# A change to a kernel

A Trainium2 kernel in Tile for eight cores. Each change is traced through the code before it is run; then its result is given, and at the end why.

## The inputs

From the reference program:

~~~python
D_MODEL = 1024
BATCH = 1
SEQ = 512
DEPTH = 2
CHUNK = 64
EPS = 1e-6
N_EVEN = (DEPTH + 1) // 2
N_ODD = DEPTH // 2
A_WIDTH = 512
A_BLOCKS = 8
A_BLOCK = A_WIDTH // A_BLOCKS
CONV_WIDTH = 4
RG_C = 8.0
B_HEADS = 8
B_HEAD_DIM = 64
B_WIDTH = B_HEADS * B_HEAD_DIM
LEFT_CHUNKS = 8
BAND = LEFT_CHUNKS + 1
REL_CLIP = 256
AB_IN = 2 * A_WIDTH + 3 * B_WIDTH
AB_MIX = A_WIDTH + B_WIDTH
C_HEADS = 8
C_DK = 128
C_DV = 128
C_WIDTH = C_HEADS * C_DK
C_IN = 2 * C_HEADS * C_DK + 2 * C_HEADS * C_DV
N_GROUPS = 4
EXPERTS_PER_GROUP = 8
N_EXPERTS = N_GROUPS * EXPERTS_PER_GROUP
TOP_K = 2
D_EXPERT = 512
MOE_BLOCK = 128
kernel_name = "hybrid_rglru_chunkattn_hgrn2_hmoe"
_drawn_inputs = setup_float32
def setup_float32(seed: int = 0) -> dict:
    key = jax.random.key(0)
    ks = jax.random.split(key, 24)
    def nrm(k, shape, scale):
        return jax.random.normal(k, shape, jnp.float32) * scale
    u = jax.random.uniform(ks[11], (N_EVEN, A_WIDTH), jnp.float32, minval=0.9, maxval=0.999)
    log_a = jnp.log(u) / RG_C
    rg_lambda = log_a - jnp.log(-jnp.expm1(log_a))
    return {
        "x": nrm(ks[0], (BATCH, SEQ, D_MODEL), 1.0),
        "norm_mix_g": 1.0 + nrm(ks[1], (DEPTH, D_MODEL), 0.02),
        "norm_ffn_g": 1.0 + nrm(ks[2], (DEPTH, D_MODEL), 0.02),
        "norm_final_g": 1.0 + nrm(ks[3], (D_MODEL,), 0.02),
        "ab_w_in": nrm(ks[4], (N_EVEN, D_MODEL, AB_IN), D_MODEL ** -0.5),
        "ab_conv_w": nrm(ks[5], (N_EVEN, CONV_WIDTH, A_WIDTH), CONV_WIDTH ** -0.5),
        "ab_conv_b": nrm(ks[6], (N_EVEN, A_WIDTH), 0.01),
        "rg_w_a": nrm(ks[7], (N_EVEN, A_BLOCKS, A_BLOCK, A_BLOCK), A_BLOCK ** -0.5),
        "rg_b_a": nrm(ks[8], (N_EVEN, A_WIDTH), 0.01),
        "rg_w_x": nrm(ks[9], (N_EVEN, A_BLOCKS, A_BLOCK, A_BLOCK), A_BLOCK ** -0.5),
        "rg_b_x": nrm(ks[10], (N_EVEN, A_WIDTH), 0.01),
        "rg_lambda": rg_lambda,
        "attn_rel_bias": nrm(ks[12], (N_EVEN, B_HEADS, 2 * REL_CLIP + 1), 0.1),
        "ab_w_out": nrm(ks[13], (N_EVEN, AB_MIX, D_MODEL), AB_MIX ** -0.5),
        "c_w_in": nrm(ks[14], (N_ODD, D_MODEL, C_IN), D_MODEL ** -0.5),
        "c_lb_logits": nrm(ks[15], (N_ODD + 1, C_WIDTH), 0.5),
        "c_norm_g": 1.0 + nrm(ks[16], (N_ODD, C_HEADS * C_DV), 0.02),
        "c_w_out": nrm(ks[17], (N_ODD, C_HEADS * C_DV, D_MODEL), (C_HEADS * C_DV) ** -0.5),
        "moe_router_group": nrm(ks[18], (DEPTH, D_MODEL, N_GROUPS), D_MODEL ** -0.5),
        "moe_router_expert": nrm(ks[19], (DEPTH, D_MODEL, N_EXPERTS), D_MODEL ** -0.5),
        "moe_w_gate": nrm(ks[20], (DEPTH, N_EXPERTS, D_MODEL, D_EXPERT), D_MODEL ** -0.5),
        "moe_w_up": nrm(ks[21], (DEPTH, N_EXPERTS, D_MODEL, D_EXPERT), D_MODEL ** -0.5),
        "moe_w_down": nrm(ks[22], (DEPTH, N_EXPERTS, D_EXPERT, D_MODEL), D_EXPERT ** -0.5),
    }
def setup_float32(seed=0):
    import zlib
    import numpy as np
    out = dict(_drawn_inputs(seed))
    spreads = {}
    factors = {'norm_final_g': 8.991, 'rg_b_a': 22.563, 'rg_b_x': 5.039, 'c_norm_g': 3.296}
    for name, (base, spread) in spreads.items():
        noise = np.random.default_rng([zlib.crc32(name.encode()), seed]).standard_normal(out[name].shape)
        drawn = base * np.exp(spread * noise) if base else spread * noise
        out[name] = __import__('jax').numpy.asarray(drawn.astype(out[name].dtype))
    for name, factor in factors.items():
        out[name] = (out[name] * factor).astype(out[name].dtype)
    return out
def setup_inputs():
    return {k: jnp.asarray(v).astype(jnp.bfloat16) for k, v in setup_float32(0).items()}
~~~

## The kernel

This version passes the check below. Parts that the changes do not touch are left out, as marked.

~~~python
import contextlib
import ml_dtypes
import numpy as np
import concourse.bass as bass
from concourse import mybir
from concourse.kernels.custom_comms import mesh
BF = mybir.dt.bfloat16
F32 = mybir.dt.float32
FR = mybir.dt.float32r
U8 = mybir.dt.uint8
I32 = mybir.dt.int32
ACT = mybir.ActivationFunctionType
OP = mybir.AluOpType
AX = mybir.AxisListType
G = [list(range(8))]
C8 = ("core_a", "core_b", "hbm")
CAP = 64
EPS = 1e-6
OVERFLOW = True
PACE = (2, 4, 0, 0)
def input_shard_spec():
    return {
        "ab_conv_w": (None, None, C8),
        "ab_conv_b": (None, C8),
        "rg_w_a": (None, C8, None, None),
        "rg_b_a": (None, C8),
        "rg_w_x": (None, C8, None, None),
        "rg_b_x": (None, C8),
        "rg_lambda": (None, C8),
        "attn_rel_bias": (None, C8, None),
        "ab_w_out": (None, None, C8),
        "c_lb_logits": (None, C8),
        "c_norm_g": (None, C8),
        "c_w_out": (None, None, C8),
        "moe_router_group": (None, C8, None),
        "moe_router_expert": (None, C8, None),
        "moe_w_gate": (None, C8, None, None),
        "moe_w_up": (None, C8, None, None),
        "moe_w_down": (None, C8, None, None),
    }
def const_table():
    p = np.arange(128)[:, None]
    f = np.arange(128)[None, :]
    ident = (p == f)
    anti = (p + f == 127)
    tri = (p < f)
    iota = np.broadcast_to(np.arange(1, CAP + 1)[None, :], (128, CAP))
    causal = (p <= f)
    tokpt = np.broadcast_to(np.stack([np.tile(p + 1, (1, 4)), np.broadcast_to(np.arange(4)[None, :], (128, 4))], axis=2).reshape(128, 8), (128, 8))
    return np.ascontiguousarray(np.concatenate([ident, anti, tri, causal, iota, tokpt], axis=1).astype(ml_dtypes.bfloat16))
def kernel(tc, ins, outs):
    with contextlib.ExitStack() as es:
        Kernel(tc, ins, outs, es).run()
class Kernel:
    def __init__(self, tc, ins, outs, es):
        self.tc, self.nc, self.ins, self.out = tc, tc.nc, ins, outs[0]
        self.cp = es.enter_context(tc.sbuf_pool(name="cp", bufs=1))
        self.wp = es.enter_context(tc.sbuf_pool(name="wp", bufs=4))
        self.ps = es.enter_context(tc.psum_pool(name="ps", bufs=8))
    fixed = None
    def bank(self, shape, dt=F32):
        if self.fixed:
            self.fixed.append(self.fixed.pop(0))
            b = self.fixed[0][:]
            n = int(np.prod(shape[1:]))
            b = (b if dt is F32 else b.bitcast(dt))[0:shape[0], 0:n]
            if len(shape) == 3:
                b = b.rearrange("p (a b) -> p a b", a=shape[1])
            if len(shape) == 4:
                b = b.rearrange("p (a b c) -> p a b c", a=shape[1], b=shape[2])
            return b
        return self.ps.tile(shape, dt, name="bank", tag="bank")
    @contextlib.contextmanager
    def exchange(self, *outs):
        with self.tc.collective(replica_groups=G, shared_outs=list(outs), sems=len(outs)) as cc:
            sems = list(cc.sems)
            def send(dst, src, **pattern):
                sem = sems.pop(0)
                inc = cc.remote_dma_broadcast_einops(dst, src, remote_sem=sem, **(pattern or {"repeat": "R p f -> S p R f"}))
                cc.wait_inc(sem, inc, acquire=[dst])
            yield send
    def table(self, name):
        return self.nc.scalar.preload_act_table_set(name)
    def after(self, inst, gate):
        info = mybir.DependencyInfo(mybir.DependencyClass.Sync, mybir.DependencyReason.DATA)
        self.tc.add_manual_dep(inst.ins, gate.ins.name, info, reason="pace")
    def run(self):
        with self.tc.manual_schedule(engines={mybir.EngineType.Activation}):
            self.body()
    def body(self):
        with self.stage("m0"):
            self.load_early()
            self.prep()
            mix = self.mixer0()
        with self.stage("e0"):
            h = self.moe(0, mix)
        with self.stage("m1"):
            mix = self.mixer1(h)
        with self.stage("e1"):
            self.moe(1, mix)
    @contextlib.contextmanager
    def stage(self, name):
        with self.tc.sbuf_pool(name=name, bufs=1, reuse_waits="tile") as self.sp:
            yield
    def load_early(self):
        nc, ins, cp, sp = self.nc, self.ins, self.cp, self.sp
        self.wif = sp.tile([128, 8, 320], FR, name="wif", tag="wif")
        self.xn = [sp.tile([128, 1024], BF, name="xn%d" % t, tag="x%d" % t) for t in range(4)]
        xv = ins["x"][0].rearrange("(t p) d -> p t d", p=128)
        tab = const_table()
        self.cb = cp.tile([128, tab.shape[1]], BF, name="cb")
# ... lines 112 to 114 left out
        self.rowsA = sp.tile([32, 128], BF, name="rowsA")
# ... lines 116 to 118 left out
        ext = sp.tile([1, 640], BF, name="ext")
# ... lines 120 to 123 left out
        self.wi = sp.tile([128, 8, 320], BF, name="wi", tag="wi")
# ... lines 125 to 133 left out
        self.wgb = sp.tile([64, 2, 64], BF, name="wgb")
# ... lines 135 to 137 left out
        extd = nc.dram_tensor("extd", [1, 640], BF)
        g.dma_start(out=extd[:, :], in_=ext[:])
        self.toep = sp.tile([128, 512], BF, name="toep")
        src = extd[0:1, 0:512]
        g.dma_start(out=self.toep[:], in_=bass.AP(src.tensor, src.offset, [[1, 128], [1, 512]]))
        self.rowsB = cp.tile([64, 128], BF, name="rowsB")
# ... lines 144 to 148 left out
        self.wr = cp.tile([128, 2, 36], BF, name="wr")
# ... lines 150 to 154 left out
        self.wo = [cp.tile([128, 8, 128], BF, name="wo%d" % l) for l in range(2)]
        self.wc = cp.tile([128, 8, 512], BF, name="wc")
        self.gfin = cp.tile([128, 128], BF, name="gfin")
# ... lines 158 to 166 left out
    def piece(self, dst, src):
        self.pieces.append((dst, src))
    def expert_pieces(self, l, es=(0, 1, 2, 3)):
        ins, wp = self.ins, self.wp
        for e in es:
            wg = wp.tile([128, 8, 512], BF, name="wg")
            wu = wp.tile([128, 8, 512], BF, name="wu")
            wd = wp.tile([128, 4, 1024], BF, name="wd")
            for w, name in ((wg, "moe_w_gate"), (wu, "moe_w_up"), (wd, "moe_w_down")):
                v = ins[name][l, e].rearrange("(k p) f -> p k f", p=128)
                n = v.shape[1] // 2
                for h in range(2):
                    self.piece(w[:, h * n:(h + 1) * n, :], v[:, h * n:(h + 1) * n, :])
            self.wexp.append((wg, wu, wd))
    def fetch(self, n, gate=None):
        for _ in range(min(n, len(self.pieces))):
            dst, src = self.pieces.pop(0)
            d = self.nc.sync.dma_start(out=dst, in_=src)
            if gate is not None:
                self.after(d, gate)
    def prep(self):
# ... lines 188 to 191 left out
        self.hGh = [cp.tile([128, 8, 256], BF, name="hGh%d" % h) for h in range(2)]
        self.mixG = cp.tile([128, 2, 8, 256], BF, name="mixG")
        self.lgG = [cp.tile([128, 8, 74], F32, name="lgG%d" % h) for h in range(2)]
        self.onesb = cp.tile([128, 128], BF, name="onesb")
        nc.vector.memset(self.onesb[:], 1.0)
        self.tokpt = cb[:, 512 + CAP:520 + CAP].rearrange("p (t a) -> p t a", a=2)
        self.iotok = cp.tile([128, 512], mybir.dt.float16, name="iotok")
        one = sp.tile([128, 1], F32, name="one")
        nc.gpsimd.memset(one[:], 1.0)
        nc.vector.tensor_tensor_scan(self.iotok[:], one[:].to_broadcast([128, 512]), one[:].to_broadcast([128, 512]), 0.0, OP.mult, OP.add)
        self.eps = cp.tile([128, 1], F32, name="eps")
        nc.vector.memset(self.eps[:], EPS)
        self.idf = cp.tile([128, 128], F32, name="idf")
        nc.gpsimd.tensor_copy(self.idf[:], self.idb)
        self.causal_i = cp.tile([128, 128], I32, name="ci")
        nc.gpsimd.tensor_copy(self.causal_i[:], cb[:, 384:512])
        self.va = sp.tile([128, 32], F32, name="va")
    def prep_gates(self):
        nc, sp, va = self.nc, self.sp, self.va
        t = sp.tile([64, 8], F32, name="lamt")
        v = nc.vector
        lam = va[0:64, 13:14]
        v.tensor_scalar(t[:, 0:1], lam, -1.0, None, OP.mult)
        v.tensor_tensor(t[:, 0:1], t[:, 0:1], lam, OP.min)
        nc.scalar.activation(t[:, 1:2], t[:, 0:1], ACT.Exp)
        v = nc.vector
        v.tensor_scalar(t[:, 2:3], t[:, 1:2], 1.0, None, OP.add)
        nc.scalar.activation(t[:, 3:4], t[:, 2:3], ACT.Ln)
        v.tensor_scalar(t[:, 4:5], t[:, 2:3], -1.0, None, OP.add)
        v.tensor_scalar(t[:, 5:6], t[:, 4:5], 0.0, None, OP.is_equal)
        v.tensor_tensor(t[:, 3:4], t[:, 3:4], t[:, 5:6], OP.add)
        v.tensor_tensor(t[:, 4:5], t[:, 4:5], t[:, 5:6], OP.add)
        v.reciprocal(t[:, 4:5], t[:, 4:5])
        v.tensor_tensor(t[:, 3:4], t[:, 3:4], t[:, 4:5], OP.mult)
        v.tensor_tensor(t[:, 3:4], t[:, 3:4], t[:, 1:2], OP.mult)
        v.tensor_scalar(t[:, 6:7], lam, 0.0, None, OP.min)
        v.tensor_tensor(t[:, 6:7], t[:, 6:7], t[:, 3:4], OP.subtract)
        self.c8 = sp.tile([64, 2], F32, name="c8")
        v.tensor_scalar(self.c8[:, 0:1], t[:, 6:7], 4.0, None, OP.mult)
        v.tensor_scalar(self.c8[:, 1:2], t[:, 6:7], -4.0, None, OP.mult)
        self.hb = sp.tile([128, 1], F32, name="hb")
        v.tensor_scalar(self.hb[:], va[:, 14:15], 0.5, None, OP.mult)
        self.dconv = sp.tile([64, 4, 2, 64], FR, name="dconv")
        for j in range(4):
            v.tensor_scalar(self.dconv[:, j], self.idf[0:64, 0:64].unsqueeze(1).to_broadcast([64, 2, 64]), va[0:64, 8 + j:9 + j], None, OP.mult)
        self.wgr = sp.tile([64, 128], FR, name="wgr")
        v.tensor_copy(self.wgr[:], self.wgb[:].rearrange("p a b -> p (a b)"))
    def prep_late(self):
# ... lines 240 to 242 left out
        vec = cp.tile([128, 64], F32, name="vec")
        self.vec = vec
        nc.vector.tensor_copy(vec[:], pv[:])
        self.wrf = cp.tile([128, 2, 36], F32, name="wrf")
        for l in range(2):
            nc.vector.tensor_scalar(self.wrf[:, l, :], self.wr[:, l, :], vec[:, bass.ds(self.vpid + 8 * l, 1)], None, OP.mult)
        lt = cp.tile([128, 8], F32, name="lbt")
# ... lines 250 to 258 left out
        self.gmix = cp.tile([128, 1], F32, name="gmix")
        nc.vector.tensor_copy(self.gmix[:], vec[:, bass.ds(self.vpid + 16, 1)])
    def rstd_of(self, ss, n, name):
        nc = self.nc
        o = self.cp.tile([128, n], F32, name="rstd_" + name)
        nc.scalar.activation(o[:], ss, ACT.Ln, scale=1.0 / 1024, bias=self.eps[:])
        nc.scalar.activation(o[:], o[:], ACT.Exp, scale=-0.5)
        return o
    def warm(self, n, gate=None):
        pw = self.bank([128, 480])
        for _ in range(n):
            i = self.nc.tensor.matmul(pw[:], lhsT=self.idb, rhs=self.cb[:, 0:480], start=True, stop=True)
            if gate is not None:
                info = mybir.DependencyInfo(mybir.DependencyClass.NoSync, mybir.DependencyReason.DATA)
                self.tc.add_manual_dep(i.ins, gate.ins.name, info, reason="order")
    def bcast_rows(self, rstd):
        nc, sp = self.nc, self.sp
        hl = sp.tile([128, 2, 4], BF, name="rhl")
# ... lines 277 to 283 left out
        rb = sp.tile([128, 512], F32, name="rb")
        nc.scalar.copy(rb[:], pb[:])
        return rb
    def mixer0(self):
        nc, sp, va = self.nc, self.sp, self.va
        ss = sp.tile([128, 4], F32, name="ss0")
        junk = sp.tile([128, 1024], BF, name="junk", tag="junk")
        xT = sp.tile([128, 8, 512], FR, name="xT")
        for t in range(4):
            nc.scalar.activation(junk[:], self.xn[t][:], ACT.Square, accum_out=ss[:, t:t + 1])
            for h in range(2):
# ... lines 295 to 301 left out
                else:
                    nc.vector.tensor_copy(o, pt[:])
        self.warm(15)
        pv = self.bank([128, 32], BF)
        nc.tensor.transpose(pv[:], self.rowsA[:], self.idb[0:32, 0:32])
# ... lines 307 to 318 left out
        for k in range(8):
            nc.tensor.matmul(zB[:], lhsT=wi[:, k, 128:256], rhs=xT[:, k, :], start=k == 0, stop=k == 7)
        self.prep_gates()
        self.fetch(16)
        xa = sp.tile([64, 515], FR, name="xa", tag="xa")
        nc.gpsimd.memset(xa[:, 0:3].bitcast(F32), 0.0)
        nc.vector.tensor_tensor(xa[:, 3:515], zA[0:64, :], rb[0:64, :], OP.mult)
        self.table("gelu_apprx_tanh_and_others")
        ga = sp.tile([64, 512], F32, name="ga", tag="ga")
        nc.vector.tensor_tensor(ga[:], zA[64:128, :], rb[64:128, :], OP.mult)
        gel = sp.tile([64, 512], F32, name="gel")
        nc.scalar.activation(gel[:], ga[:], ACT.Gelu_apprx_tanh)
        pc = self.bank([128, 512])
        for j in range(4):
# ... lines 333 to 335 left out
        qT = sp.tile([64, 512], FR, name="qT", tag="x0")
        kT = sp.tile([64, 512], FR, name="kT", tag="x1")
        nc.vector.scalar_tensor_tensor(qT[:], zB[0:64, :], 0.125, rb[0:64, :], OP.mult, OP.mult)
        nc.vector.tensor_tensor(kT[:], zB[64:128, :], rb[64:128, :], OP.mult)
        xc = sp.tile([128, 512], FR, name="xc", tag="x2")
# ... lines 341 to 344 left out
        th = sp.tile([128, 512], F32, name="th", tag="x3")
        nc.scalar.activation(th[:], pr[:], ACT.Tanh, scale=0.5, bias=self.hb[:])
        tt = sp.tile([64, 512], F32, name="ttanh", tag="ttanh")
        nc.scalar.activation(tt[:], th[0:64, :], ACT.Tanh, scale=self.c8[:, 1:2], bias=self.c8[:, 1:2])
        self.table("natural_log_exp_and_others")
        td = sp.tile([128, 128], BF, name="td")
# ... lines 351 to 353 left out
        vT = sp.tile([64, 512], BF, name="vT", tag="junk")
# ... lines 355 to 358 left out
        v = sp.tile([128, 4, 64], BF, name="v")
        nc.vector.tensor_copy(v[:], pvt[:])
        pSs = []
        for t in range(4):
            L = (t + 1) * 128
# ... lines 364 to 369 left out
        a = sp.tile([64, 512], F32, name="a")
        l1 = sp.tile([64, 512], F32, name="l1", tag="wif")
        l2 = sp.tile([64, 512], F32, name="l2", tag="junk")
        ix = sp.tile([64, 512], F32, name="ix", tag="xa")
        hs = sp.tile([64, 512], F32, name="hs", tag="ga")
        mix = [self.cp.tile([128, 256], BF, name="mix%d" % h) for h in range(2)]
        P = sp.tile([128, 4, 512], BF, name="P", tag="wi")
        mx = sp.tile([128, 4, 4], F32, name="mx")
        py = self.bank([128, 512])
        for t in range(4):
            nc.vector.tensor_reduce(mx[:, t, 0:1], pSs[t][:, 0:(t + 1) * 128], AX.X, OP.max, negate=True)
        def exp_of(t):
            L = (t + 1) * 128
            nc.scalar.activation(P[:, t, 0:L], pSs[t][:, 0:L], ACT.Exp, bias=mx[:, t, 0:1], accum_out=mx[:, t, 1:2])
        def attend(t):
            L = (t + 1) * 128
            nc.vector.reciprocal(mx[:, t, 2:3], mx[:, t, 1:2])
            nc.vector.tensor_scalar(P[:, t, 0:L], P[:, t, 0:L], mx[:, t, 2:3], None, OP.mult)
            pT = self.bank([128, 4, 128], BF)
            for k in range(t + 1):
                nc.tensor.transpose(pT[:, k, :], P[:, t, k * 128:(k + 1) * 128], self.idb)
            PT = sp.tile([128, 4, 128], BF, name="PT", bufs=2)
            nc.vector.tensor_copy(PT[:, 0:t + 1, :], pT[:, 0:t + 1, :])
            for k in range(t + 1):
                self.last_mm = nc.tensor.matmul(py[64:128, t * 128:L], lhsT=v[:, k, :], rhs=PT[:, k, :], start=k == 0, stop=k == t)
# ... lines 395 to 418 left out
        xres = self.cp.tile([128, 512], F32, name="xres", tag="xres")
        nc.gpsimd.tensor_copy(xres[:].unsqueeze(1), xT[:].bitcast(F32)[:, bass.ds(nc.gpsimd.partition_id(), 1), :])
        return mix, xres
    def moe(self, l, arg):
        nc, tc, cp, sp = self.nc, self.tc, self.cp, self.sp
        last = l == 1
# ... lines 425 to 427 left out
        hT = cp.tile([128, 512], F32, name="hT", tag="hT")
        mixG = [self.mixG[:, h] for h in range(2)]
        sq = cp.tile([128, 512], BF, name="sq")
        lgG, hGh, rstd = self.lgG, self.hGh, []
        lt = cp.tile([128, 4, 37], F32, name="lt")
        lgs = [cp.tile([128, 74], F32, name="lgs%d" % h) for h in range(2)]
        hb = [cp.tile([128, 2, 128], BF, name="hb%d" % h) for h in range(2)]
        hn = cp.tile([128, 512], F32, name="hn32", tag="xres") if last else None
        PEV = {mybir.EngineType.PE, mybir.EngineType.DVE}
        with self.exchange(*mixG) as send:
            for h in range(2):
                send(mixG[h], mix[h][:])
        self.warm(9, self.last_mm)
        with tc.manual_schedule(engines=PEV), self.exchange(lgG[0][:], lgG[1][:], hGh[0][:], hGh[1][:]) as send:
            for h in range(2):
                sl = slice(h * 256, h * 256 + 256)
                for r in range(8):
                    i = nc.tensor.matmul(hp[h][:], lhsT=self.wo[l][:, r, :], rhs=mixG[h][:, r, :], start=r == 0, stop=r == 7)
                    if h == 0 and r == 0:
                        self.fetch(1, i)
                nc.vector.tensor_tensor(hT[:, sl], hp[h][:], res[:, sl], OP.add)
                lg = self.bank([128, 2, 37])
                nc.scalar.activation(sq[:, sl], hT[:, sl], ACT.Square)
                for t in range(2):
                    s2 = slice(h * 256 + t * 128, h * 256 + t * 128 + 128)
                    nc.tensor.matmul(lg[:, t, 0:36], lhsT=hT[:, s2], rhs=self.wrf[:, l, :], start=True, stop=True)
                for t in range(2):
                    s2 = slice(h * 256 + t * 128, h * 256 + t * 128 + 128)
                    nc.tensor.matmul(lg[:, t, 36:37], lhsT=sq[:, s2], rhs=self.onesb[:, 0:1], start=True, stop=True)
                nc.vector.tensor_copy(lgs[h][:], lg[:].rearrange("p t c -> p (t c)"))
                send(lgG[h][:], lgs[h][:])
            pn = self.bank([128, 512])
            for t in range(4):
                s2 = slice(t * 128, t * 128 + 128)
                nc.tensor.transpose(pn[:, s2], hT[:, s2], self.idf[:])
            self.warm(14)
            for h in range(2):
                nc.vector.tensor_reduce(lt[:, 2 * h:2 * h + 2, :].rearrange("p t c -> p (t c)"), lgG[h][:].rearrange("p r c -> p c r"), AX.X, OP.add)
                rs = self.rstd_of(lt[:, 2 * h:2 * h + 2, 36], 2, "m%d" % h)
                rstd.append(rs)
                for t in range(2):
                    nc.scalar.activation(hb[h][:, t, :], pn[:, h * 256 + t * 128:h * 256 + t * 128 + 128], ACT.Copy, scale=rs[:, t:t + 1])
                send(hGh[h][:], hb[h][:].rearrange("p t d -> p (t d)"))
            if last:
                nc.scalar.copy(hn[:], pn[:])
        s4 = sp.tile([128, 4, 8], F32, name="s4")
        col = lambda j: s4[:, :, j:j + 1]
        gl = lt[:, :, 0:4]
        nc.vector.tensor_reduce(col(0), gl, AX.X, OP.max)
        g4 = sp.tile([128, 4, 4], F32, name="g4")
        nc.vector.tensor_tensor(g4[:], gl, col(0).to_broadcast([128, 4, 4]), OP.subtract)
        oh = sp.tile([128, 4, 4], F32, name="oh")
        nc.vector.tensor_scalar(oh[:], g4[:], 0.0, -1e30, OP.is_lt, OP.mult)
        el = sp.tile([128, 4, 32], F32, name="el")
# ... lines 482 to 485 left out
        o1 = sp.tile([128, 4, 32], F32, name="o1")
        nc.vector.tensor_tensor(o1[:], el[:], col(2).to_broadcast([128, 4, 32]), OP.is_equal)
        nc.vector.scalar_tensor_tensor(el[:].rearrange("p t e -> p (t e)"), o1[:].rearrange("p t e -> p (t e)"), -2e30,
                                       el[:].rearrange("p t e -> p (t e)"), OP.mult, OP.add)
        nc.vector.tensor_reduce(col(3), el[:], AX.X, OP.max)
        o2 = sp.tile([128, 4, 32], F32, name="o2")
        nc.vector.tensor_tensor(o2[:], el[:], col(3).to_broadcast([128, 4, 32]), OP.is_equal)
        mine = bass.ds(self.vpid * 4, 4)
        A = sp.tile([128, 4, 4], BF, name="A")
        nc.vector.tensor_tensor(A[:], o1[:, :, mine], o2[:, :, mine], OP.add)
        order = self.es2.enter_context(tc.manual_schedule(engines={mybir.EngineType.PE}))
        pp = self.bank([128, 4, 4])
        nc.tensor.matmul(pp[:], lhsT=self.tri, rhs=A[:], start=True, stop=False, skip_group_check=True)
        for j in range(1, 4):
            nc.tensor.matmul(pp[:, j:4, :], lhsT=self.onesb[:], rhs=A[:, 0:4 - j, :], start=False, stop=j == 3, skip_group_check=True)
        self.warm(3)
        pos = sp.tile([128, 4, 4], F32, name="pos")
        i = nc.vector.scalar_tensor_tensor(pos[:], pp[:], 1.0, A[:], OP.add, OP.mult)
        self.fetch(3, i)
        S = self.slots(pos, hGh)
        tiG = cp.tile([128, 8, 2], F32, name="tiG")
        tail = {}
        def tokens():
            tail["ti"], i = self.slot_tokens(S)
            self.fetch(30 if last else 6, i)
            with self.exchange(tiG[:]) as send:
                send(tiG[:], tail["ti"][:])
        xg = self.dispatch(l, S, hGh, tokens)
        for h in range(2):
            nc.vector.tensor_tensor(g4[:, 2 * h:2 * h + 2, :], g4[:, 2 * h:2 * h + 2, :], rstd[h][:].unsqueeze(2).to_broadcast([128, 2, 4]), OP.mult)
        nc.scalar.activation(g4[:], g4[:], ACT.Exp)
        nc.vector.tensor_reduce(col(1), g4[:], AX.X, OP.add)
        nc.vector.tensor_tensor(col(4), col(3), col(2), OP.subtract)
        for h in range(2):
            nc.vector.tensor_tensor(s4[:, 2 * h:2 * h + 2, 4:5], s4[:, 2 * h:2 * h + 2, 4:5], rstd[h][:].unsqueeze(2), OP.mult)
        nc.scalar.activation(col(4), col(4), ACT.Exp)
        nc.vector.scalar_tensor_tensor(col(5), col(4), 1.0, col(1), OP.add, OP.mult)
        nc.vector.reciprocal(col(5), col(5))
        nc.vector.tensor_tensor(col(6), col(4), col(5), OP.mult)
        gt = sp.tile([128, 2, 4, 4], F32, name="gt")
# ... lines 526 to 528 left out
        ghl = sp.tile([128, 4, 8], BF, name="ghl")
        nc.vector.tensor_copy(ghl[:, :, 0:4], gt[:, 0])
        nc.vector.tensor_tensor(ghl[:, :, 4:8], gt[:, 0], ghl[:, :, 0:4], OP.subtract)
        Aall = sp.tile([128, 4, 32], BF, name="Aall")
        nc.vector.tensor_tensor(Aall[:], o1[:], o2[:], OP.add)
        PTG = sp.tile([128, 8, 1024], BF, name="PTG")
        YG = [sp.tile([128, 8, 128], BF, name="YG%d" % pr) for pr in range(2)]
        V = nc.vector
# ... lines 537 to 541 left out
        cnt = sp.tile([128, 1], I32, name="cnt")
# ... lines 543 to 546 left out
        def combine(s):
            for t in range(4 if last else 2):
                n = 128 if last else 256
                for r in range(8):
                    y, p = YG[s][:, r, :], PTG[:, r, s * 512 + t * n:s * 512 + (t + 1) * n]
                    nc.tensor.matmul(po[t][:], lhsT=p if last else y, rhs=y if last else p, start=s == 0 and r == 0, stop=s == 1 and r == 7)
        with tc.manual_schedule(engines=PEV):
            with self.exchange(YG[0][:]) as send:
                def spread(pr, r0, r1):
                    for r in range(r0, r1):
                        V.tensor_scalar(PTG[:, r, pr * 512:(pr + 1) * 512], self.iotok[:], tiG[:, r, pr:pr + 1], None, OP.is_equal)
                e.append(self.gate_up(l, 1, xg, not last))
                spread(0, 0, 8)
                if not last:
                    hTg = self.hTg = sp.tile([128, 512], F32, name="hTg")
                    V.tensor_scalar(hTg[:], hT[:], self.gmix[:], None, OP.mult)
                e.append(self.gate_up(l, 2, xg, not last))
                Y = self.down(e[:2], 0, gs)
                send(YG[0][:], Y[:], rearrange="R P S F -> S P R F")
                if not last:
                    self.expert_pieces(1, (0, 1))
                spread(1, 0, 4)
                e.append(self.gate_up(l, 3, xg, not last))
                spread(1, 4, 8)
                Y = self.down(e[2:], 1, gs)
                if not last:
                    self.expert_pieces(1, (2, 3))
            combine(0)
        self.beyond(l, cnt, pos, ghl, hn if last else hT, last)
        with self.exchange(YG[1][:]) as send:
            send(YG[1][:], Y[:], rearrange="R P S F -> S P R F")
            if not last:
                self.fetch(2, self.evac)
        self.table("natural_log_exp_and_others")
        combine(1)
        if not last:
            h2 = cp.tile([128, 512], F32, name="h2")
            h16 = cp.tile([128, 512], BF, name="h16")
# ... lines 585 to 589 left out
        h3 = sp.tile([128, 4, 128], F32, name="h3")
        pay = [sp.tile([128, 130], F32, name="pay%d" % h) for h in range(2)]
# ... lines 592 to 594 left out
        ob = sp.tile([128, 4, 1024], BF, name="ob")
        ov = self.out[0].rearrange("(t p) d -> p t d", p=128)
        payG = [sp.tile([128, 8, 130], F32, name="payG%d" % h) for h in range(2)]
# ... lines 598 to 605 left out
        for h in range(2):
            st = sp.tile([128, 2], F32, name="st%d" % h)
# ... lines 608 to 617 left out
    def slots(self, pos, hG):
        nc = self.nc
        P = self.sp.tile([128, 4, 4, CAP], BF, name="Pd")
        for t in range(4):
            nc.vector.tensor_tensor(P[:, t], pos[:, t, :].unsqueeze(2).to_broadcast([128, 4, CAP]),
                                    self.iota.unsqueeze(1).to_broadcast([128, 4, CAP]), OP.is_equal)
        return P
    def dispatch(self, l, P, hGh, then=None):
        nc = self.nc
        xg = self.sp.tile([128, 8, 4 * CAP], BF, name="xg")
# ... lines 628 to 640 left out
    def slot_tokens(self, P):
        nc = self.nc
        w = 2 * CAP
        ti = self.sp.tile([128, 2], F32, name="ti")
        tp = self.sp.tile([128, 2, 2], F32, name="tp")
# ... lines 646 to 655 left out
    def slot_gates(self, P, ghl):
        nc = self.nc
        gs = self.sp.tile([128, 2, 8], F32, name="gs", bufs=2)
        gc = self.sp.tile([128, 2], F32, name="gc", bufs=2)
# ... lines 660 to 672 left out
    def slots_T(self, P):
        nc = self.nc
        w = 2 * CAP
        PT = self.sp.tile([128, 2, 512], BF, name="PTm")
        if w < 128:
            nc.vector.memset(PT[:], 0.0)
        for s in range(2):
            pt = self.bank([128, 512], BF)
            for t in range(4):
                nc.tensor.transpose(pt[0:w, t * 128:(t + 1) * 128], P[:, t, 2 * s:2 * s + 2].rearrange("p e s -> p (e s)"), self.idb)
            i = nc.scalar.copy(PT[0:w, s, :], pt[0:w, :])
        return PT, i
    def gate_up(self, l, e, xg, pace=False):
        nc, sp = self.nc, self.sp
        wg, wu, wd = self.wexp[l * 4 + e]
        pg = self.bank([128, 2, 4, CAP])
        sg = sp.tile([128, 4 * CAP], F32, name="sg", bufs=2)
        he = sp.tile([128, 4, CAP], BF, name="he", bufs=4)
        for i, ww in ((0, wg), (1, wu)):
            for m in range(4):
                for k in range(8):
                    nc.tensor.matmul(pg[:, i, m, :], lhsT=ww[:, k, m * 128:(m + 1) * 128],
                                     rhs=xg[:, k, e * CAP:(e + 1) * CAP], start=k == 0, stop=k == 7)
        nc.scalar.activation(sg[:], pg[:, 0].rearrange("p m s -> p (m s)"), ACT.Silu)
        i = nc.vector.tensor_tensor(he[:].rearrange("p m s -> p (m s)"), pg[:, 1].rearrange("p m s -> p (m s)"), sg[:], OP.mult)
        if pace:
            self.fetch(PACE[e], i)
        return he, wd
    def down(self, hes, pr, gc, name="Y"):
        nc = self.nc
        w = 2 * CAP
        Y = self.sp.tile([128, 8, 128], BF, name=name, bufs=2)
        if w < 128:
            nc.vector.memset(Y[:], 0.0)
        pY = [self.bank([128, 512]) for _ in range(2)]
        for h in range(2):
            for m in range(4):
                for j, (he, wd) in enumerate(hes):
                    nc.tensor.matmul(pY[h][j * CAP:(j + 1) * CAP, :], lhsT=he[:, m, :], rhs=wd[:, m, h * 512:(h + 1) * 512],
                                     start=m == 0, stop=m == 3)
        for h in range(2):
            o = Y[0:w, 4 * h:4 * h + 4, :].rearrange("p s d -> p (s d)")
            if h:
                self.evac = nc.scalar.activation(o, pY[h][0:w, :], ACT.Copy, scale=gc[0:w, pr:pr + 1])
            else:
                nc.vector.tensor_scalar(o, pY[h][0:w, :], gc[0:w, pr:pr + 1], None, OP.mult)
        return Y
    def beyond(self, l, cnt, pos, ghl, res, last):
        nc, tc = self.nc, self.tc
        if OVERFLOW:
            load = nc.values_load(cnt[0:1, 0:1], min_val=0, max_val=512)
            with tc.If(load > CAP):
                self.overflow(l, pos, ghl, res, last)
    def overflow(self, l, pos, ghl, res, last):
# ... lines 727 to 730 left out
        with tc.For_i(0, 512 // CAP - 1):
            nc.vector.tensor_scalar(pos[:], pos[:], float(-CAP), None, OP.add)
            P = self.slots(pos, hGh)
            xg = self.dispatch(l, P, hGh)
            gc = self.slot_gates(P, ghl)
            PT, _ = self.slots_T(P)
# ... lines 737 to 759 left out
    def mixer1(self, arg):
# ... lines 761 to 763 left out
        sq = sp.tile([128, 512], BF, name="sq1")
        s1 = sp.tile([128, 4], F32, name="s1")
        sG = self.cp.tile([128, 8, 4], F32, name="sG")
# ... lines 767 to 778 left out
        def project_z(n, j, h):
            for k in range(8):
                i = nc.tensor.matmul(z[n][h][:], lhsT=wc[:, k, j * 128:(j + 1) * 128], rhs=hGh[h][:, k, :], start=k == 0, stop=k == 7)
            return i
        HALF = [slice(0, 256), slice(256, 512)]
        st = sp.tile([128, 4], F32, name="st1")
# ... lines 785 to 799 left out
        T = lambda n, dt=F32, shape=(128, 512): sp.tile(list(shape), dt, name=n)
        V, A, P = nc.vector, nc.scalar, nc.gpsimd
        zf, uf, l1, l2, lf = T("zf"), T("uf"), T("l1f"), T("l2f"), T("lff")
        zq, uq, eq, zg, sg = T("zq"), T("uq"), T("eq"), T("zg"), T("silg")
        rm, Af = T("rm"), T("Af", BF, (128, 4, 128))
        P.memset(rm[:], 1.0)
        P.memset(rm[:].rearrange("p (c s) -> p c s", s=128)[:, :, 0:1], 0.0)
        P.memset(Af[:], 0.0)
        b, d = T("b", F32, (128, 4, 4, 32)), T("d", F32, (128, 4, 4, 32))
        fl = lambda x: x.rearrange("p t c s -> p (t c s)")
        ch = lambda x: x.rearrange("p t c s -> p (t c) s")
        ga = T("gam", F32, (128, 4, 15))
        qh, kh, qs, ke = [T(n, BF, (128, 4, 4, 32)) for n in ("qh", "kh", "qs", "ke")]
        qr = [T("qr%d" % r, BF, (128, 4, 3 - r, 32)) for r in range(3)]
        kn, v, Vb = [T(n, BF, (128, 4, 128)) for n in ("kn", "v1", "Vb")]
        Vst = T("Vst", F32, (128, 4, 128))
        pa = self.bank([128, 4, 128])
        pU = self.bank([128, 4, 128])
        with self.tc.manual_schedule(engines={mybir.EngineType.DVE}):
            for h, sl in enumerate(HALF):
                V.tensor_tensor(zf[:, sl], z["f"][h][:], rb[:, sl], OP.mult)
                V.tensor_scalar(zf[:, sl], zf[:, sl], -80.0, None, OP.max)
                A.activation(uf[:, sl], zf[:, sl], ACT.Exp, scale=-1.0)
                A.activation(l1[:, sl], uf[:, sl], ACT.Ln, bias=1.0)
                A.activation(l2[:, sl], uf[:, sl], ACT.Ln, scale=self.lb, bias=1.0)
                P.tensor_tensor(zf[:, sl], zf[:, sl], l1[:, sl], OP.add)
            for h, sl in enumerate(HALF):
                V.tensor_tensor(zq[:, sl], z["q"][h][:], rb[:, sl], OP.mult)
                V.tensor_scalar(uq[:, sl], zq[:, sl], -1.0, 80.0, OP.mult, OP.min)
            for sl in HALF:
                A.activation(uq[:, sl], uq[:, sl], ACT.Exp)
                A.activation(uq[:, sl], uq[:, sl], ACT.Ln, bias=1.0)
            for h, sl in enumerate(HALF):
                ts = slice(2 * h, 2 * h + 2)
                mid = b[:, ts, :, 15]
                V.tensor_tensor(lf[:, sl], l2[:, sl], l1[:, sl], OP.subtract)
                V.tensor_tensor_scan(fl(b[:])[:, sl], rm[:, sl], lf[:, sl], 0.0, OP.mult, OP.add)
                i = V.tensor_tensor(ch(d[:, ts]), ch(b[:, ts]), mid.rearrange("p t c -> p (t c)").unsqueeze(2).to_broadcast([128, 8, 32]), OP.subtract)
                V.scalar_tensor_tensor(l1[:, sl], fl(d[:, ts]), -80.0, zf[:, sl], OP.max, OP.add)
                A.activation(fl(kh[:, ts]), l1[:, sl], ACT.Exp, scale=-1.0, bias=self.lnk)
                V.tensor_tensor(ga[:, ts, 10:14], b[:, ts, 3, 31:32].to_broadcast([128, 2, 4]), mid, OP.subtract)
                o = 0
                for r in range(3):
                    V.tensor_tensor(ga[:, ts, o:o + 3 - r], mid[:, :, r + 1:4], mid[:, :, r:r + 1].to_broadcast([128, 2, 3 - r]), OP.subtract)
                    o += 3 - r
                V.tensor_copy(ga[:, ts, 6:10], mid)
                V.tensor_copy(ga[:, ts, 14:15], b[:, ts, 3, 31:32])
                A.activation(ga[:, ts], ga[:, ts], ACT.Exp)
                V.scalar_tensor_tensor(eq[:, sl], fl(d[:, ts]), 80.0, uq[:, sl], OP.min, OP.subtract)
                A.activation(eq[:, sl], eq[:, sl], ACT.Exp)
                for t in range(2 * h, 2 * h + 2):
                    A.activation(v[:, t, :], zv[:, t, :], ACT.Copy, scale=rstd[:, t:t + 1])
                if h == 0:
                    for h2, s2 in enumerate(HALF):
                        V.tensor_tensor(zg[:, s2], z["g"][h2][:], rb[:, s2], OP.mult)
                        P.tensor_scalar(sg[:, s2], zg[:, s2], -1.0, 80.0, OP.mult, OP.min)
            for h, sl in enumerate(HALF):
                ts = slice(2 * h, 2 * h + 2)
                two = range(2 * h, 2 * h + 2)
                for t in two:
                    V.tensor_tensor(ke[:, t], kh[:, t], ga[:, t, 10:14].unsqueeze(2).to_broadcast([128, 4, 32]), OP.mult)
                V.tensor_tensor(fl(qh[:, ts]), zq[:, sl], eq[:, sl], OP.mult)
                pk = self.bank([128, 2, 128], BF)
                for t in two:
                    nc.tensor.transpose(pk[:, t - 2 * h, :], ke[:, t].rearrange("p c s -> p (c s)"), self.idb)
                A.copy(kn[:, ts], pk[:])
                for t in two:
                    nc.tensor.matmul(pU[:, t, :], lhsT=kn[:, t, :], rhs=v[:, t, :], start=True, stop=True)
                for t in two:
                    o = 0
                    for r in range(3):
                        V.tensor_tensor(qr[r][:, t], qh[:, t, r + 1:4], ga[:, t, o:o + 3 - r].unsqueeze(2).to_broadcast([128, 3 - r, 32]), OP.mult)
                        o += 3 - r
                    P.tensor_tensor(qs[:, t], qh[:, t], ga[:, t, 6:10].unsqueeze(2).to_broadcast([128, 4, 32]), OP.mult)
                    for r in range(4):
                        i = nc.tensor.matmul(pa[32 * r:32 * r + 32, t, 32 * r:32 * r + 32], lhsT=kh[:, t, r, :], rhs=qh[:, t, r, :], start=True, stop=True)
                        if r < 3:
                            nc.tensor.matmul(pa[32 * r:32 * r + 32, t, 32 * r + 32:128], lhsT=kh[:, t, r, :], rhs=qr[r][:, t].rearrange("p c s -> p (c s)"), start=True, stop=True)
                if h:
                    self.warm(9, i)
                for r in range(4):
                    rs = slice(32 * r, 32 * r + 32)
                    if r < 3:
                        A.copy(Af[rs, ts, 32 * r + 32:128], pa[rs, ts, 32 * r + 32:128])
                    V.copy_predicated(Af[rs, ts, 32 * r:32 * r + 32], self.causal_i[rs, 32 * r:32 * r + 32].unsqueeze(1).to_broadcast([32, 2, 32]),
                                      pa[rs, ts, 32 * r:32 * r + 32])
                for t in two:
                    if t == 0:
                        V.tensor_copy(Vst[:, 0, :], pU[:, 0, :])
                    elif t < 3:
                        V.scalar_tensor_tensor(Vst[:, t, :], Vst[:, t - 1, :], ga[:, t, 14:15], pU[:, t, :], OP.mult, OP.add)
                    if t < 3:
                        A.copy(Vb[:, t, :], Vst[:, t, :])
                if h == 0:
                    for s2 in HALF:
                        A.activation(sg[:, s2], sg[:, s2], ACT.Exp)
                        A.activation(sg[:, s2], sg[:, s2], ACT.Ln, bias=1.0)
                        A.activation(sg[:, s2], sg[:, s2], ACT.Exp, scale=-1.0)
                        P.tensor_tensor(sg[:, s2], sg[:, s2], zg[:, s2], OP.mult)
            mix = [self.cp.tile([128, 256], BF, name="mix%d" % h) for h in range(2)]
            for h in range(2):
                po = self.bank([128, 256])
                for t2 in range(2):
                    t = 2 * h + t2
                    o = po[:, t2 * 128:(t2 + 1) * 128]
                    if t:
                        nc.tensor.matmul(o, lhsT=Vb[:, t - 1, :], rhs=qs[:, t].rearrange("p c s -> p (c s)"), start=True, stop=False)
                    nc.tensor.matmul(o, lhsT=v[:, t, :], rhs=Af[:, t, :], start=t == 0, stop=True)
                osq = sp.tile([128, 256], BF, name="osq%d" % h)
                A.activation(osq[:], po[:], ACT.Square)
                pq = self.bank([128, 256])
                self.last_mm = nc.tensor.matmul(pq[:], lhsT=self.onesb[:], rhs=osq[:], start=True, stop=True)
                rl = sp.tile([128, 256], F32, name="rl%d" % h)
                A.activation(rl[:], pq[:], ACT.Ln, scale=1.0 / 128, bias=self.eps[:])
                A.activation(rl[:], rl[:], ACT.Exp, scale=-0.5)
                osb = sp.tile([128, 256], F32, name="osb%d" % h)
                V.scalar_tensor_tensor(osb[:], po[:], vec[:, 24:25], sg[:, h * 256:(h + 1) * 256], OP.mult, OP.mult)
                V.tensor_tensor(mix[h][:], osb[:], rl[:], OP.mult)
        return mix, hT
~~~

## The check

Each version is built for the chip and then run in the instruction-level simulator with its race detector on. The run must end, and the outputs must be finite and agree with the reference within bounds. A version can fail by a data race, a semaphore race, a deadlock, NaN or inf, wrong values, a read of memory that it has not written, or a refusal by the build. The simulator fills memory that was never written with NaN and refuses most reads of bytes that still belong to an earlier tile. Tile gives a tile its slot at its first write; tiles of one tag take their slots in the order in which the code first writes them, while other ready work may be reordered; a deadlock over slots is found when the kernel is built.

## Change 1, to the kernel above

~~~diff
--- before.py
+++ after.py
@@ -17,7 +17,7 @@
 CAP = 64
 EPS = 1e-6
 OVERFLOW = True
-PACE = (2, 4, 0, 0)
+PACE = (0, 1, 0, 0)
 def input_shard_spec():
     return {
         "ab_conv_w": (None, None, C8),
@@ -319,7 +319,7 @@
         for k in range(8):
             nc.tensor.matmul(zB[:], lhsT=wi[:, k, 128:256], rhs=xT[:, k, :], start=k == 0, stop=k == 7)
         self.prep_gates()
-        self.fetch(16)
+        self.fetch(15)
         xa = sp.tile([64, 515], FR, name="xa", tag="xa")
         nc.gpsimd.memset(xa[:, 0:3].bitcast(F32), 0.0)
         nc.vector.tensor_tensor(xa[:, 3:515], zA[0:64, :], rb[0:64, :], OP.mult)
@@ -440,11 +440,12 @@
         self.warm(9, self.last_mm)
         with tc.manual_schedule(engines=PEV), self.exchange(lgG[0][:], lgG[1][:], hGh[0][:], hGh[1][:]) as send:
             for h in range(2):
-                sl = slice(h * 256, h * 256 + 256)
                 for r in range(8):
                     i = nc.tensor.matmul(hp[h][:], lhsT=self.wo[l][:, r, :], rhs=mixG[h][:, r, :], start=r == 0, stop=r == 7)
                     if h == 0 and r == 0:
                         self.fetch(1, i)
+            for h in range(2):
+                sl = slice(h * 256, h * 256 + 256)
                 nc.vector.tensor_tensor(hT[:, sl], hp[h][:], res[:, sl], OP.add)
                 lg = self.bank([128, 2, 37])
                 nc.scalar.activation(sq[:, sl], hT[:, sl], ACT.Square)
@@ -460,7 +461,7 @@
             for t in range(4):
                 s2 = slice(t * 128, t * 128 + 128)
                 nc.tensor.transpose(pn[:, s2], hT[:, s2], self.idf[:])
-            self.warm(14)
+            self.warm(20)
             for h in range(2):
                 nc.vector.tensor_reduce(lt[:, 2 * h:2 * h + 2, :].rearrange("p t c -> p (t c)"), lgG[h][:].rearrange("p r c -> p c r"), AX.X, OP.add)
                 rs = self.rstd_of(lt[:, 2 * h:2 * h + 2, 36], 2, "m%d" % h)
@@ -501,7 +502,7 @@
         self.warm(3)
         pos = sp.tile([128, 4, 4], F32, name="pos")
         i = nc.vector.scalar_tensor_tensor(pos[:], pp[:], 1.0, A[:], OP.add, OP.mult)
-        self.fetch(3, i)
+        self.fetch(4, i)
         S = self.slots(pos, hGh)
         tiG = cp.tile([128, 8, 2], F32, name="tiG")
         tail = {}
@@ -563,6 +564,8 @@
                 e.append(self.gate_up(l, 2, xg, not last))
                 Y = self.down(e[:2], 0, gs)
                 send(YG[0][:], Y[:], rearrange="R P S F -> S P R F")
+                if not last:
+                    self.fetch(2, self.evac)
                 if not last:
                     self.expert_pieces(1, (0, 1))
                 spread(1, 0, 4)
@@ -852,7 +855,12 @@
                 if h == 0:
                     for h2, s2 in enumerate(HALF):
                         V.tensor_tensor(zg[:, s2], z["g"][h2][:], rb[:, s2], OP.mult)
-                        P.tensor_scalar(sg[:, s2], zg[:, s2], -1.0, 80.0, OP.mult, OP.min)
+                        V.tensor_scalar(sg[:, s2], zg[:, s2], -1.0, 80.0, OP.mult, OP.min)
+                    for s2 in HALF:
+                        A.activation(sg[:, s2], sg[:, s2], ACT.Exp)
+                        A.activation(sg[:, s2], sg[:, s2], ACT.Ln, bias=1.0)
+                        A.activation(sg[:, s2], sg[:, s2], ACT.Exp, scale=-1.0)
+                        P.tensor_tensor(sg[:, s2], sg[:, s2], zg[:, s2], OP.mult)
             for h, sl in enumerate(HALF):
                 ts = slice(2 * h, 2 * h + 2)
                 two = range(2 * h, 2 * h + 2)
@@ -875,27 +883,17 @@
                         i = nc.tensor.matmul(pa[32 * r:32 * r + 32, t, 32 * r:32 * r + 32], lhsT=kh[:, t, r, :], rhs=qh[:, t, r, :], start=True, stop=True)
                         if r < 3:
                             nc.tensor.matmul(pa[32 * r:32 * r + 32, t, 32 * r + 32:128], lhsT=kh[:, t, r, :], rhs=qr[r][:, t].rearrange("p c s -> p (c s)"), start=True, stop=True)
-                if h:
-                    self.warm(9, i)
-                for r in range(4):
-                    rs = slice(32 * r, 32 * r + 32)
-                    if r < 3:
-                        A.copy(Af[rs, ts, 32 * r + 32:128], pa[rs, ts, 32 * r + 32:128])
-                    V.copy_predicated(Af[rs, ts, 32 * r:32 * r + 32], self.causal_i[rs, 32 * r:32 * r + 32].unsqueeze(1).to_broadcast([32, 2, 32]),
-                                      pa[rs, ts, 32 * r:32 * r + 32])
                 for t in two:
                     if t == 0:
-                        V.tensor_copy(Vst[:, 0, :], pU[:, 0, :])
-                    elif t < 3:
-                        V.scalar_tensor_tensor(Vst[:, t, :], Vst[:, t - 1, :], ga[:, t, 14:15], pU[:, t, :], OP.mult, OP.add)
-                    if t < 3:
-                        A.copy(Vb[:, t, :], Vst[:, t, :])
-                if h == 0:
-                    for s2 in HALF:
-                        A.activation(sg[:, s2], sg[:, s2], ACT.Exp)
-                        A.activation(sg[:, s2], sg[:, s2], ACT.Ln, bias=1.0)
-                        A.activation(sg[:, s2], sg[:, s2], ACT.Exp, scale=-1.0)
-                        P.tensor_tensor(sg[:, s2], sg[:, s2], zg[:, s2], OP.mult)
+                        A.copy(Vst[:, 0, :], pU[:, 0, :])
+                        A.copy(Vb[:, 0, :], pU[:, 0, :])
+            self.warm(9, i)
+            keep = self.causal_i[:].unsqueeze(1).to_broadcast([128, 2, 128])
+            V.copy_predicated(Af[:, 0:2, :], keep, pa[:, 0:2, :])
+            for t in (1, 2):
+                V.scalar_tensor_tensor(Vst[:, t, :], Vst[:, t - 1, :], ga[:, t, 14:15], pU[:, t, :], OP.mult, OP.add)
+                A.copy(Vb[:, t, :], Vst[:, t, :])
+            V.copy_predicated(Af[:, 2:4, :], keep, pa[:, 2:4, :])
             mix = [self.cp.tile([128, 256], BF, name="mix%d" % h) for h in range(2)]
             for h in range(2):
                 po = self.bank([128, 256])
~~~

### Trace

1. Hunks in order.
 - `PACE` becomes (0, 1, 0, 0): DMA counts on the sync queue after each `gate_up`.
 - mixer0 `fetch(16)` becomes `fetch(15)`.
 - moe: the `hp[0]` and `hp[1]` matmuls are both issued before any `hT`, `lg` or `sq` work. This touches PSUM tag "bank" and PE/DVE order.
 - `warm(14)` becomes `warm(20)`.
 - `fetch(3, i)` becomes `fetch(4, i)`.
 - A new `fetch(2, self.evac)` follows the `YG[0]` send when `not last`.
 - mixer1: the clamp of `sg` moves from Pool to DVE, and the `sg` chain moves ahead of the second `HALF` loop.
 - mixer1: the per-block `Af` copies, the per-half `Vst`/`Vb` work and `warm` inside the loop are removed. ACT now copies `pU[:, 0, :]`. After the loop come `warm(9, i)`, two whole-width `copy_predicated` calls and the scan for t = 1, 2.

2. Fetch counts, layer 0. Up to the end of `tokens()` the old sum is 16+1+3+6 = 26 and the new sum is 15+1+4+6 = 26. So `gate_up(…, 0, …)` finds the same number of pieces issued. `expert_pieces` yields 4×6 = 24 pieces per layer. Next comes `gate_up` 0: old 28, new 26. Then `gate_up` 1: old 32, new 27. The new `fetch(2, self.evac)` brings the new count to 29 before `expert_pieces(1, (0, 1))`, and the last fetch gives 31 against 34. Which pieces `load_early` puts in the list besides experts is left out, so the order of the `wc` and `wo[1]` pieces cannot be settled here.

3. Fetch counts, layer 1. The printed fetches are 1, 4 and 30, and the printed fetches over both layers sum to 31+35 = 66 against 68 before. Layer 1 adds 24 pieces, so by the printed fetches alone up to 42 other pieces would still be drained before its first `gate_up`. `fetch` itself is bounded by `min(n, len(self.pieces))`, so an excess count does no harm.

4. Is `self.evac` defined at the new fetch? `Y = self.down(e[:2], 0, gs)` runs just before it, and its h = 1 branch sets `self.evac = nc.scalar.activation(...)`. The DMA waits for that ACT instruction, which needs no later DMA of layer 1 weights. No cycle arises there: layer 0 experts 2 and 3 need their pieces, and those precede the layer 1 pieces in the list.

5. The moe reorder. PE now runs 8 matmuls into `hp[0]`, then 8 into `hp[1]`, then the `lg` products of half 0. `hp[1]` depends only on `mixG[1]`, which the previous exchange fills. DVE adds `hT[:, 0:256]`, copies `lgs[0]`, adds half 1 and copies `lgs[1]`. PE waits for `hT` half 0 and DVE then waits for `lg`; neither is waiting on something queued behind itself. `sl` is redefined in the second loop, and its only uses are there. The two `hp` tiles were already distinct, and the two `lg` banks are taken in the same order as each other, but `hp[1]` is now first written before the `lg` bank of half 0.

6. `warm(20)` rewrites a single bank six more times with `start=True, stop=True`, and nothing reads it. More trips cost time only.

7. The `sg` chain. DVE writes `zg`, then `sg[:, s2]` by `V.tensor_scalar`, both SBUF F32 and legal. ACT then runs Exp, Ln, Exp, and Pool multiplies by `zg`. The producers come earlier in the DVE order, and the next DVE work (`ke`, `qh`) waits on ACT results issued before this chain. The final reader is `osb`, after the loop. The `h` of the inner loop is named `h2`, so the outer index is intact. The old second block is gone, so the sigmoid is not applied twice.

8. `Vst`/`Vb`. For t = 0 ACT reads `pU[:, 0, :]` after its matmul and writes F32 `Vst` and BF `Vb`. For t = 1 and 2 DVE uses `Vst[:, t-1]`, `ga[:, t, 14:15]` and `pU[:, t]`, and ACT copies each. `Vb[:, 0..2]` covers `Vb[:, t - 1, :]` for t = 1..3. Values and order agree with the old scan. `pU` is one bank (4×128×4 B = 2048 B); the PE writes, ACT reads and DVE reads of it are ordered by Tile's bank tracking.

9. Operands of the new `copy_predicated`: output `Af[:, 0:2, :]` BF [128, 2, 128], mask I32 broadcast to the same shape, data `pa` F32. The dtypes match the old call and one input is PSUM, which is allowed. All start at partition 0.

10. Which bytes of `pa` exist? The writers are `pa[32*r:32*r+32, t, 32*r:32*r+32]` and, for r < 3, `pa[32*r:32*r+32, t, 32*r+32:128]`.
 - r = 0: partitions 0-31, columns 0-127.
 - r = 1: partitions 32-63, columns 32-127.
 - r = 2: partitions 64-95, columns 64-127.
 - r = 3: partitions 96-127, columns 96-127.

 So for every t, columns 0-31 of quadrant 1, 0-63 of quadrant 2 and 0-95 of quadrant 3 have no writer. That is 6 of 16 blocks.

11. Do the new reads touch them? `pa[:, 0:2, :]` spans all 128 partitions and all 128 columns, so yes. The old code read only `pa[rs, ts, 32*r+32:128]` and the diagonal blocks, exactly the written set. Does `start=True` fill the gap? The Trainium skill's PSUM page says `first_mm` clears bits, not data, and unwritten bytes keep their old data. So the gap holds whatever an earlier "bank" tile left, or NaN.

12. Does the mask save it? `causal` is p <= f. In quadrant r every kept element has f >= p >= 32r, which is written. The masked elements keep the zero of `P.memset(Af[:], 0.0)`. So the values in `Af` are right even over NaN. The mask selects what is stored, though; the source access pattern still streams every element. The eight-slot tag "bank" has served many tiles before `pa`, so the six blocks carry an earlier tile's bytes, and the check refuses such a read.

13. Could another line write those blocks first? `pa` is made by `self.bank([128, 4, 128])`; no memset of it is printed, and `warm` uses its own tile. No printed line closes this.

14. Weighing. The fetch counts, moe reorder, `sg` chain and state scan hold on the printed lines. The wide predicated read of `pa` covers unwritten blocks on every schedule and is met in mixer1, at the first `copy_predicated`. The forecast is a refused read of bytes that still hold another tile's data. The remaining doubt is whether masked source elements count as read; if they do not, the values come out right and the version passes.

Verdict before the run: it reads memory that it has not written, or goes out of bounds (chance of passing: 37 in 100).

### Result

The version read memory that it had not written, or went out of bounds.

~~~text
concourse.bass_interp.WorkerFailure: Worker process crashed during simulation: 1 (exit code 1), 2 (exit code 1), 3 (exit code 1), 4 (exit code 1), 5 (exit code 1), 6 (exit code 1), 7 (exit code 1), 8 (exit code 1)
Worker 1 raised RuntimeError: Attempt to read data for psum tensor bank_1826 (id: 71) accessed memory that's potentially conflicting with
- bank_1677 (line 72, id: 64)
(The other workers' errors are in this exception's `raised`, and on stderr.)
~~~

## Trying a fix

Steps 10 to 12 hold: bank_1826 (id 71) is likely `pa`, and bank_1677 (id 64, line 72, the tile call in `bank`) the earlier tile in its slot. Both wide `copy_predicated` calls need the six unwritten blocks written first; one memset of `pa` keeps the calls.

~~~diff
--- before.py
+++ after.py
@@ -862,4 +862,5 @@
                         A.activation(sg[:, s2], sg[:, s2], ACT.Exp, scale=-1.0)
                         P.tensor_tensor(sg[:, s2], sg[:, s2], zg[:, s2], OP.mult)
+            V.memset(pa[:], 0.0)
             for h, sl in enumerate(HALF):
                 ts = slice(2 * h, 2 * h + 2)
~~~

The memset writes every byte of `pa`; each `start=True` product then overwrites its own blocks, and the mask drops the zeroed ones. `pa` now claims its slot before `pk` and `pU`, which could deadlock if an older bank waited on later DVE work. All printed DVE reads of `z` and ACT reads of `zv` precede the memset, so that looks unlikely. The memset adds no tile. A fault later in layer 1 may still have been hidden. Chance of passing: 88 in 100.

The patched version passed the check.

The run confirms that `pa` was the refused tile and that its unwritten blocks were the cause; both wide copies stay and nothing of the change is given up. The memset quiets the check while the stored `Af` stays the same, since the mask drops those blocks. The patched version was not run on a chip.

## Why change 1 failed

The deciding rule is the stated check, a refusal of bytes that still belong to an earlier tile, and the run shows that masked source elements count as read. Before the change the reads took only the diagonal blocks and `pa[rs, ts, 32 * r + 32:128]`, exactly the written set. As `causal` is `p <= f`, by the code a chip would store the same `Af`; not run.

The trace in hindsight. The forecast of step 14 was right, and steps 10 to 13 decided it; the result settles its doubt. Step 7 is false in "the next DVE work (`ke`, `qh`) waits on ACT results issued before this chain": the chain stands under `if h == 0` in the loop that computes `lf`, so the next DVE work is the h = 1 pass, and that half's `kh`, `ga` and `eq` activations come after the chain. Step 1's "ahead of the second `HALF` loop" is wrong for the same reason: the chain sits inside the third enumerated one, before the fourth. Step 4's piece order and step 5's "already distinct" `hp` tiles rest on left-out lines, so step 14 goes too far in saying that the fetch counts and the moe reorder "hold on the printed lines". Step 5's "depends only on `mixG[1]`" is false too, since those products also read `self.wo[l]`. The patched version keeps the fetch counts that steps 2 and 3 left open.

To carry over. When per-block reads of a tile are merged into one wider predicated read, compare the full source rectangle with the union of everything written to the tile before it, by matmul, memset or any other instruction, since this checker counts masked elements as read.
